# A change to a kernel

A Trainium2 kernel in raw Bass. Each change is traced through the code before it is run; then its result is given, and at the end why.

## The inputs

From the reference program:

~~~python
D_MODEL = 1024
BATCH = 1
SEQ = 128
DEPTH = 1
DEC_BATCH = 1
DEC_SEQ = 1024
PAST_LEN = 128
GRID_W = 64
D_FOURIER = 512
N_FOURIER_GROUPS = 8
FOURIER_GROUP = D_FOURIER // N_FOURIER_GROUPS
D_RWKV = D_MODEL - D_FOURIER
HEAD_SIZE = 64
N_RWKV_HEADS = D_RWKV // HEAD_SIZE
DECAY_LORA = 64
ICLR_LORA = 64
GATE_LORA = 128
D_RWKV_IN = 3 * D_RWKV + 2 * DECAY_LORA + 2 * ICLR_LORA + GATE_LORA
D_IN = D_FOURIER + D_RWKV_IN
D_FF = 2816
N_MOD = 9
RMS_EPS = 1e-6
GN_EPS = 64e-5
kernel_name = 'hybrid_fnet_rwkv7_diffusion_step'
_drawn_inputs = setup_inputs
def setup_inputs(seed: int = 0) -> dict:
    key = jax.random.key(seed)
    ks = jax.random.split(key, 32)
    f32 = jnp.float32
    def nrm(k, shape, s):
        return jax.random.normal(k, shape, f32) * s
    def unif(k, shape, lo, hi):
        return jax.random.uniform(k, shape, f32, lo, hi)
    L = DEPTH
    st_shape = (DEC_BATCH, DEPTH, N_RWKV_HEADS, HEAD_SIZE, HEAD_SIZE)
    return {
        'x_prompt': nrm(ks[0], (BATCH, SEQ, D_MODEL), 1.0),
        'x_sample': nrm(ks[1], (DEC_BATCH, DEC_SEQ, D_MODEL), 1.0),
        'state_fwd': nrm(ks[2], st_shape, 0.5),
        'state_bwd': nrm(ks[3], st_shape, 0.5),
        'c': nrm(ks[4], (DEC_BATCH, D_MODEL), 1.0),
        'c_ctx': nrm(ks[5], (D_MODEL,), 1.0),
        'w_mod': nrm(ks[6], (L, D_MODEL, N_MOD * D_MODEL), 0.5 * D_MODEL ** -0.5),
        'b_mod': nrm(ks[7], (L, N_MOD * D_MODEL), 0.02),
        'norm_g': 1.0 + nrm(ks[8], (L, 3, D_MODEL), 0.05),
        'ffn_w_gate': nrm(ks[9], (L, 2, D_MODEL, D_FF), D_MODEL ** -0.5),
        'ffn_w_up': nrm(ks[10], (L, 2, D_MODEL, D_FF), D_MODEL ** -0.5),
        'ffn_w_down': nrm(ks[11], (L, 2, D_FF, D_MODEL), D_FF ** -0.5),
        'w_in': nrm(ks[12], (L, D_MODEL, D_IN), D_MODEL ** -0.5),
        'shift_mu': unif(ks[13], (L, D_RWKV_IN), 0.2, 0.8),
        'decay_w0': unif(ks[14], (L, 2, D_RWKV), -6.0, -1.0),
        'decay_w2': nrm(ks[15], (L, 2, DECAY_LORA, D_RWKV), 0.5 * DECAY_LORA ** -0.5),
        'iclr_a0': nrm(ks[16], (L, 2, D_RWKV), 0.1),
        'iclr_a2': nrm(ks[17], (L, 2, ICLR_LORA, D_RWKV), 0.5 * ICLR_LORA ** -0.5),
        'gate_g2': nrm(ks[18], (L, GATE_LORA, D_RWKV), GATE_LORA ** -0.5),
        'k_k': 0.85 + nrm(ks[19], (L, D_RWKV), 0.05),
        'k_a': 1.0 + nrm(ks[20], (L, D_RWKV), 0.05),
        'r_k': nrm(ks[21], (L, D_RWKV), 0.1),
        'ln_x_w': 1.0 + nrm(ks[22], (L, D_RWKV), 0.05),
        'ln_x_b': nrm(ks[23], (L, D_RWKV), 0.02),
        'w_out': nrm(ks[24], (L, D_MODEL, D_MODEL), D_MODEL ** -0.5),
        'final_norm': 1.0 + nrm(ks[25], (D_MODEL,), 0.05),
    }
def setup_inputs(seed=0):
    import zlib
    import numpy as np
    out = dict(_drawn_inputs(seed))
    spreads = {}
    factors = {'state_fwd': 8.0, 'state_bwd': 8.0, 'ln_x_w': 8.0, 'ln_x_b': 34.479}
    for name, (base, spread) in spreads.items():
        noise = np.random.default_rng([zlib.crc32(name.encode()), seed]).standard_normal(out[name].shape)
        drawn = base * np.exp(spread * noise) if base else spread * noise
        out[name] = jnp.asarray(drawn.astype(out[name].dtype))
    for name, factor in factors.items():
        out[name] = (out[name] * factor).astype(out[name].dtype)
    return out
~~~

## The kernel

This version passes the check below. Parts that the changes do not touch are left out, as marked.

~~~python
from collections import namedtuple
from contextlib import ExitStack
from itertools import count
import numpy as np
import concourse.bass as bass
from concourse import mybir
ALU = mybir.AluOpType
ACT = mybir.ActivationFunctionType
F32 = mybir.dt.float32
F32R = mybir.dt.float32r
BF16 = mybir.dt.bfloat16
P = 128
D = 1024
KD = D // P
TS = 1024
TP = 128
T = TS + TP
NT = T // P
NC = 3
CW = T // NC
# ... lines 21 to 26 left out
NP = DH // P
HS = 64
NCH = T // HS
SCH = TS // HS
BI = 16
NZ = 15
# ... lines 33 to 40 left out
C_ID, C_MASK, C_ONE, C_BLK, C_CLS, C_OFF = 0, 128, 384, 512, 640, 644
# ... lines 42 to 62 left out
def fresh(name, count=count()):
    return f"{name}{next(count)}"
class Steps:
    def __init__(self, sem, names):
        self.sem, self.names, self.n = sem, list(names), 0
        self.count = {name: i + 1 for i, name in enumerate(self.names)}
        assert len(self.count) == len(self.names)
# ... lines 70 to 73 left out
    def wait(self, eng, name):
        eng.wait_ge(self.sem, self.count[name])
class Stage:
    def __init__(self, nc):
        self.nc, self.sems, self.ctx, self.tag = nc, [], ExitStack(), ""
    def sem(self, name):
        s = self.ctx.enter_context(self.nc.semaphore(name + self.tag))
        self.sems.append(s)
        return s
    def __enter__(self):
        self.ctx.__enter__()
        return self
    def block(self):
        return self.nc.Block()
    def __exit__(self, *a):
        if a[0] is None:
            with self.nc.Block() as block:
                @block.sync
                def _(sp):
                    for s in self.sems:
                        sp.sem_clear(s)
        return self.ctx.__exit__(*a)
# ... lines 96 to 99 left out
def keep_clock(pe, sb, out, columns, n=1):
    for _ in range(n):
# ... lines 102 to 109 left out
def open_stage(nc, io, sb):
    W = NMOD // 3
    with Stage(nc) as st, nc.psum_tensor("op_ps0", [P, 8, 512], F32) as ps, \
            nc.sbuf_tensor("ld_x", [P, NT, D], F32) as xin, nc.sbuf_tensor("ld_p", [P, 2, P], F32) as prow, \
            nc.sbuf_tensor("md_w", [P, W, KD, D], F32) as w, nc.sbuf_tensor("md_c", [P, KD, 32], F32) as cpad, \
            nc.sbuf_tensor("md_sum", [P, 512], F32) as sums, nc.sbuf_tensor("md_q", [P, 2, 16], F32) as quad, \
            nc.sbuf_tensor("md_n", [P, 2, T], F32) as tmp:
# ... lines 117 to 120 left out
        x_in, w_in = [st.sem(f"x_in{t}") for t in range(NT)], [st.sem(f"w_in{n}") for n in range(W)]
# ... lines 122 to 124 left out
        dve_t = Steps(st.sem("dve_s"), ["prm", "bias"] + [f"x{n}" for n in range(0, 2 * NT, 2)] + ["c"] +
                      [name for j in range(W) for name in [f"sum{j}"] + [f"quad{j}_{q}" for q in range(4)] + [f"mod{j}"]] +
                      ["b", "sc", "g", "h"])
        act_t = Steps(st.sem("act_s"), ["c", "c_ctx"] + [f"x{n}" for n in range(1, 2 * NT, 2)])
# ... lines 129 to 134 left out
        with st.block() as block:
            @block.sync
            def _(sp):
                sp.dma_start(sb["cst"][:, :], io["consts"]).then_inc(consts_in, 16)
                for t in range(0, NT):
                    src = io["x_sample"][0, t * P:(t + 1) * P, :] if t * P < TS else io["x_prompt"][0, :, :]
                    sp.dma_start(xin[:, t, :], src).then_inc(x_in[t], 16)
                for j in range(W):
                    sp.dma_start(w[:, j, :, :], wsrc[:, :, j * D:(j + 1) * D]).then_inc(w_in[j], 16)
            @block.gpsimd
            def _(pool):
                pool.memset(cpad[:, :, :], 0.0).then_inc(c_zero, 1)
# ... lines 147 to 171 left out
            def _(pe):
# ... lines 173 to 190 left out
                for j in range(W):
                    pe.wait_ge(w_in[j], 16)
# ... lines 193 to 255 left out
        last = dve.tensor_tensor(m, m, sb["prm"][:, at + i * KD:at + (i + 1) * KD].unsqueeze(2).to_broadcast([P, KD, 2]), ALU.mult)
# ... lines 257 to 259 left out
class Modulation:
    COLS, BLOCKS = 768, 8
    def __init__(self, st, io, sb, tmp, ps):
        flat = tmp.rearrange("p a t -> p (a t)")
        self.sb, self.ps, self.w = sb, ps[:, 0:2 * self.COLS // P], flat[:, 0:self.COLS]
        self.acc = flat[:, self.COLS:3 * self.COLS].rearrange("p (s n) -> p s n", s=2)
        self.src = io["w_mod"].rearrange("l (k p) n -> p (l k) n", p=P)
        self.w_in, self.used, self.summed, self.kept = st.sem("mod_in"), st.sem("mod_used"), st.sem("mod_summed"), st.sem("mod_kept")
        self.steps = Steps(st.sem("mod_fix"), ["b", "sc", "g", "h"])
    def load(self, act, g, k):
        if k or not isinstance(g, int):
            act.wait_ge(self.used, g * (2 * KD) + (2 * k - 2 * KD))
        else:
            act.wait_ge(self.kept, 1)
        act.dma_start(self.w, self.src[:, k, bass.ds(g * self.COLS + (NMOD // 3 * D - self.COLS), self.COLS)]).then_inc(self.w_in, 16)
    def slice(self, dve, g, k, vectors=(0, 1)):
        for s in vectors:
            if s == vectors[0]:
                dve.wait_ge(self.w_in, g * (16 * KD) + (16 * (k + 1) - 16 * KD))
# ... lines 279 to 285 left out
    def sum(self, pe, g, n):
        if n >= 2 * self.COLS // P:
            return
        if n == 0:
            pe.wait_ge(self.used, g * (2 * KD) - 2 * KD)
            pe.wait_ge(self.kept, g - 1)
# ... lines 292 to 296 left out
    def keep(self, dve, g):
        dve.wait_ge(self.summed, g - 1)
        n = self.COLS // P
        dve.tensor_scalar(self.sb["mod"][:, bass.ds(g * n + (NMOD // 3 * KD - 2 * n), n), :],
                          self.ps.rearrange("p (j s) -> p j s", s=2), float(D), None, ALU.mult).then_inc(self.kept, 1)
    def finish(self, dve):
        dve.wait_ge(self.kept, self.BLOCKS + 1)
        finish_modulation(dve, self.sb, self.steps, range(1, 3))
class Stats:
    def __init__(self, st, sb, order, ring, acc, ps):
        self.sb, self.order, self.ring, self.acc, self.ps = sb, order, ring, acc, ps
        rest = [piece for piece in order if piece[1]]
        self.slot = {piece: n % 3 for n, piece in enumerate(rest)}
        self.front = {piece: rest[n - 3] for n, piece in enumerate(rest) if n >= 3}
        self.pe_t = Steps(st.sem("stat_pe"), [f"sum{c}" for c in range(NC)])
        self.act_t = Steps(st.sem("stat_act"), [f"sq{c}_{k}" for c, k in order] + ["root"])
        self.dve_t = Steps(st.sem("stat_dve"), [f"acc{c}_{k}" for c, k in rest] + ["mean", "inv"])
    def square(self, act, c, k):
        if (c, k) in self.front:
            self.dve_t.wait(act, "acc{}_{}".format(*self.front[c, k]))
# ... lines 317 to 342 left out
class Norm:
    def __init__(self, st, sb, i, h_hi, h_lo, nrm, wide, ps, banks):
        self.sb, self.i, self.h_hi, self.h_lo, self.nrm, self.wide, self.ps, self.banks = sb, i, h_hi, h_lo, nrm, wide, ps, banks
        names = lambda name, c: [f"{name}{c}_{k}" for k in range(KD)]
        self.pe_t = Steps(st.sem("norm_pe"), [f"wide{c}" for c in range(NC)])
        self.act_t = Steps(st.sem("norm_act"), [x for c in range(NC) for x in names("hi", c)])
        self.dve_t = Steps(st.sem("norm_dve"), [f"wide{c}" for c in range(NC)] + [x for c in range(NC) for x in self.chunk(c)])
# ... lines 350 to 358 left out
    def ready(self, eng, c):
# ... lines 360 to 365 left out
    def pe(self, pe, chunks=range(NC)):
        for c in chunks:
            self.dve_t.wait(pe, f"wide{c}")
            if self.banks[c] in self.banks[0:c]:
                self.dve_t.wait(pe, f"n{self.banks.index(self.banks[c])}_{KD - 1}")
            for t in range(NC):
                at = (c * NC + t) * P
                last = pe.matmul(self.ps[:, self.banks[c], t * P:(t + 1) * P], self.wide[:, at:at + P],
                                 self.sb["cst"][:, C_ID:C_ID + P], start=True, stop=True)
            self.pe_t.did(f"wide{c}", last)
# ... lines 376 to 384 left out
    def dve_head(self, dve):
        for c in range(NC):
            self.dve_t.did(f"wide{c}", dve.tensor_copy(
                self.wide[:, c * CW:(c + 1) * CW].rearrange("p (t n) -> p t n", t=NC),
                self.sb["inv"][:, c * NC:(c + 1) * NC].unsqueeze(2).to_broadcast([P, NC, P])))
# ... lines 390 to 411 left out
def ffn_stage(nc, io, sb, f, h_hi, h_lo):
    UNITS, RAW = 6, 3
    G0, U0, G1, U1, D0, D1 = range(UNITS)
    x = sb["x"]
    with Stage(nc) as st, nc.psum_tensor(f"ff_ps{f}", [P, 8, 512], F32) as ps, \
            nc.sbuf_tensor(f"ff_raw{f}", [P, RAW, D], F32) as raw, nc.sbuf_tensor(f"ff_whi{f}", [P, UNITS, D], F32R) as w_hi, \
            nc.sbuf_tensor(f"ff_wlo{f}", [P, UNITS, D], F32R) as w_lo, \
            nc.sbuf_tensor(f"ff_s{f}", [P, 4, CW], F32) as buf, nc.sbuf_tensor(f"ff_n{f}", [P, 2, T], F32) as tmp, \
            nc.sbuf_tensor(f"ff_uhi{f}", [P, 2, T], F32R) as hid_hi, nc.sbuf_tensor(f"ff_ulo{f}", [P, 2, T], F32R) as hid_lo:
# ... lines 421 to 440 left out
        with st.block() as block:
            @block.sync
            def _(sp):
                for u in range(RAW):
                    sp.dma_start(unit_dst(raw, u, u), unit_src(0, u)).then_inc(raw_in[u], 16)
                def rest(g):
                    for u in range(RAW, UNITS):
                        sp.wait_ge(w_lo_s, g * UNITS + (u - RAW + 1))
                        sp.dma_start(unit_dst(raw, u, u % RAW), unit_src(g, u)).then_inc(raw_in[u % RAW], 16)
                with sp.Fori(0, GROUPS - 1) as g:
                    rest(g)
                    for u in range(RAW):
                        sp.wait_ge(w_lo_s, g * UNITS + (u + RAW + 1))
                        sp.dma_start(unit_dst(raw, u, u), unit_src(g + 1, u)).then_inc(raw_in[u], 16)
                rest(GROUPS - 1)
            @block.tensor
            def _(pe):
                def group(g, first, last_one=False, rest=None):
                    if first:
                        norm.pe(pe)
                    for t in range(TILES):
                        c, m = t // 2, t % 2
                        cols = slice(c * CW, (c + 1) * CW)
                        for which, base, free, done in ((G0, 0, gate_free, gate_done), (U0, 2, up_free, up_done)):
# ... lines 465 to 476 left out
                            last.then_inc(done, 1)
# ... lines 478 to 560 left out
            def _(dve):
# ... lines 562 to 617 left out
                if rest:
                    dve.sem_inc(rest.kept, 1)
# ... lines 620 to 632 left out
def project_stage(nc, io, sb, h_hi, h_lo, zd, u):
    RAW = 2
    with Stage(nc) as st, nc.psum_tensor("pj_ps", [P, 8, 512], F32) as ps, \
            nc.sbuf_tensor("pj_raw", [P, RAW, D], F32) as raw, nc.sbuf_tensor("pj_whi", [P, 2, D], F32R) as w_hi, \
            nc.sbuf_tensor("pj_wlo", [P, 2, D], F32R) as w_lo, nc.sbuf_tensor("pj_z", [P, 2, T], F32) as z, \
            nc.sbuf_tensor("pj_zo", [P, 2, T], F32) as zo, nc.sbuf_tensor("pj_mu", [P, NZ, 7], F32) as mu, \
            nc.sbuf_tensor("pj_n", [P, 2, T], F32) as tmp:
# ... lines 640 to 649 left out
        def load(sp, i, slot):
            col = (i + NU) * P if not isinstance(i, int) or i < NZ else (i - NZ) * P
            sp.dma_start(raw[:, slot, :].rearrange("p (k n) -> p k n", k=KD), wsrc[:, :, bass.ds(col, P)])\
              .then_inc(raw_in[slot], 16)
        with st.block() as block:
            @block.sync
            def _(sp):
                def store(i, b):
                    sp.wait_ge(shifted, i + 1)
                    dst = zd[bass.ds(i, 1), :, :].rearrange("a p t -> p (a t)")
                    sp.dma_start(dst, zo[:, b, :]).then_inc(z_out[b], 16)
# ... lines 661 to 737 left out
            def _(dve):
# ... lines 739 to 752 left out
                def z_tile(i, b, stored):
# ... lines 754 to 765 left out
                    for n, (dst, src, j) in enumerate(adds):
                        dve.wait_ge(own, i * ADDS + (n + 1))
                        ins = dve.scalar_tensor_tensor(dst, src, m[:, j:j + 1], dst, ALU.mult, ALU.add)
# ... lines 769 to 774 left out
                norm.dve_head(dve)
# ... lines 776 to 783 left out
                        z_tile(i * 2 + b, b, i * 16)
                        lower(i * 2 + (b + 2), b)
# ... lines 786 to 792 stand in the diff
            nc.sbuf_tensor("fo_f", [P, 2, 256], F32) as feat, nc.sbuf_tensor("fo_eo", [P, 2, NP, H], F32) as eo, \
            nc.sbuf_tensor("fo_t", [P, HT, 2, NP, P], F32) as f, nc.sbuf_tensor("fo_fp", [P, NP, 256], F32) as fp, \
            nc.sbuf_tensor("fo_fh", [1, NP, P], F32) as fh, \
            nc.sbuf_tensor("fo_tab", [P, HT, 2, H], F32) as tab, nc.sbuf_tensor("fo_tabp", [P, 2, TP], F32) as tabp, \
            nc.sbuf_tensor("fo_alt", [P, H], F32) as alt, nc.sbuf_tensor("fo_s", [P, NP, H], F32) as sine, \
# ... lines 798 to 803 stand in the diff
                      [f"{n}{j}" for j in range(NP) for n in ("plus", "minus")])
        act_t = Steps(st.sem("act_s"), ["p0", "p1", "h"] + [n for n in TOK if n[0] == "o"] + ["prompt"] +
                      [f"S{j}" for j in range(NP)])
        with st.block() as block:
            @block.sync
            def _(sp):
                sp.dma_start(feat[:, :, :], io["feat"]).then_inc(feat_in, 16)
# ... lines 811 to 817 stand in the diff
                    dve_t.wait(sp, f"minus{j}")
# ... lines 819 to 824 stand in the diff
                for half in range(2):
# ... lines 826 to 870 left out
            def _(dve):
                dve_t.did("zero", dve.memset(eo[:, 1, :, 0:1], 0.0))
                dve_t.did("first", dve.tensor_copy(eo[:, 0, :, 0:1], u[:, :, 0:1]))
                for a, op in enumerate((ALU.add, ALU.subtract)):
                    dve_t.did("eo"[a], dve.tensor_tensor(eo[:, a, :, 1:H], u[:, :, 1:H], u[:, :, TS - 1:H:-1], op))
                for t in range(HT):
                    pe_t.wait(dve, f"e{t}")
                    dve_t.did(f"e{t}", dve.tensor_copy(f[:, t, 0, :, :],
                                                       ps[:, (3 + t) % 8, :].rearrange("p (j n) -> p j n", j=NP)))
                pe_t.wait(dve, "mid")
                dve_t.did("mid", dve.tensor_copy(y[:, :, H:H + 1], ps[:, 4, 0:NP].unsqueeze(2)))
                for j in range(NP):
                    pe_t.wait(dve, f"C{j}")
                    act_t.wait(dve, f"S{j}")
                    dve_t.did(f"plus{j}", dve.tensor_tensor(y[:, j, 0:H], ps[:, j, :], sine[:, j, :], ALU.add))
                    dve_t.did(f"minus{j}", dve.tensor_tensor(y[:, j, TS - 1:H:-1], ps[:, j, 1:H], sine[:, j, 1:H], ALU.subtract))
            @block.scalar
            def _(act):
# ... lines 889 to 899 left out
                act_t.did("prompt", act.activation(y[:, :, TS:T], ps[:, 3, :].rearrange("p (j n) -> p j n", j=NP), ACT.Copy))
# ... lines 901 to 906 stand in the diff
    gate = rw.work[:, 3 * T:4 * T]
    b3 = lambda t: t.rearrange("p (c n) -> p c n", c=NC)
    cols3 = lambda c: slice(c * CW, (c + 1) * CW)
    inv = rw.mp[:, 0, 0:2 * NT]
    par = lambda n: rw.pp[:, PP[n]:PP[n] + 1]
    with Stage(nc) as st, nc.psum_tensor("op_ps", [P, 8, 512], F32) as ps, \
            nc.sbuf_tensor("op_m", [P, MS, T], F32) as m, nc.sbuf_tensor("op_hi", [P, KD, T], F32R) as m_hi, \
            nc.sbuf_tensor("op_lo", [P, KD, T], F32R) as m_lo, nc.sbuf_tensor("op_raw", [P, RAW, D], F32) as raw, \
            nc.sbuf_tensor("op_whi", [P, 2, D], F32R) as w_hi, nc.sbuf_tensor("op_wlo", [P, 2, D], F32R) as w_lo:
        order = [(c, o) for o in range(KD) for c in range(NC)]
        stats = Stats(st, sb, order, rw.work[:, 3 * T:4 * T], rw.work[:, 4 * T:5 * T], ps[:, 0, :])
# ... lines 918 to 920 left out
        act_t = Steps(st.sem("act_s"), ["w0", "sq", "w1", "gate", "m0", "sqrt", "m1", "m2", "m3", "m4", "affine", "m5", "m6", "m7"] +
                      [f"w{o}" for o in range(2, KD)])
        dve_t = Steps(st.sem("dve_s"), ["y", "centre", "w0", "w1", "var", "m0", "inv", "wide", "m1", "m2", "norm0", "norm1", "m3",
                                        "norm2", "m4", "bonus", "m5", "gate", "m6", "m7"] +
# ... lines 925 to 928 left out
        with st.block() as block:
            @block.sync
            def _(sp):
                def load(o):
                    sp.dma_start(raw[:, o % 2, :].rearrange("p (k n) -> p k n", k=KD), wsrc[:, :, o * P:(o + 1) * P])\
                        .then_inc(raw_in[o % 2], 16)
                load(0)
                load(1)
                for k in range(LAST):
                    if k >= MS:
                        dve_t.wait(sp, f"m{k - MS}")
                    sp.dma_start(m[:, k % MS, :], md[k, :, :]).then_inc(m_in[k % MS], 16)
                sp.dma_start(x[:, :, :], xd.rearrange("k p t -> p k t")).then_inc(x_in, 16)
                for o in range(2, KD):
                    dve_t.wait(sp, f"w{o - 2}")
                    load(o)
# ... lines 945 to 1027 left out
            def _(dve):
# ... lines 1029 to 1059 left out
                dve_t.did("bonus", dve.tensor_tensor(y, y, rw.bonus[:, :], ALU.add))
                row(5)
                act_t.wait(dve, "gate")
                dve_t.wait(dve, "bonus")
# ... lines 1064 to 1080 left out
                for c, o in order[-2:]:
                    stats.add(dve, c, o)
# ... lines 1083 to 1101 stand in the diff
        self.bk = sbuf("bk", [P, 2, NCH, 2, HS])
        self.gr = sbuf("gr", [P, 2, 2, NCH, 2 * HS])
# ... lines 1104 to 1116 stand in the diff
        self.sw, self.ai = [[w[:, n * T:(n + 1) * T] for n in (m, m + 1)] for m in (0, 2)]
        self.e1, self.e2 = [[self.work[:, n * T:(n + 1) * T], g[:, m * T:(m + 1) * T]] for n, m in ((3, 4), (4, 5))]
def by_chunk(t):
    return t.rearrange("p (c n) -> p c n", c=NCH)
def reverse(t, d):
    return t[:, ::-1] if d else t
def head_sums(pe, sb, ps, x, tiles=range(NT)):
    for t in tiles:
        last = pe.matmul(ps[:, 2 * t:2 * t + 2], x[:, t * P:(t + 1) * P], sb["cst"][:, C_BLK:C_BLK + P:HS],
                         start=True, stop=True)
# ... lines 1127 to 1129 left out
        last = pe.matmul(ps[:, t * P:(t + 1) * P], wide[:, (c * NC + t) * P:(c * NC + t + 1) * P],
                         sb["cst"][:, C_ID:C_ID + P], start=True, stop=True)
# ... lines 1132 to 1139 left out
PREP_DVE = {3: (("ss_0", "ss_1"), ("kd0_0", )), 4: (("ss_2", ), ("kd0_1", )), 5: ((), ("inv", )), 6: (("wide", ), ()),
            7: (("kd0_2", ), ("scan0_0", )), 8: (("kk_0", ), ("scan0_1", )), 9: (("kk_1", ), ()), 10: (("kk_2", ), ("ak0_0", )),
            11: (("ak0_1", ), ("scan0_2", )), 12: (("ak0_2", ), ()), 13: (("ak1_0", ), ()), 14: (("kd1_0", ), ("ak1_1", )),
# ... lines 1143 to 1149 stand in the diff
        self.act_t = Steps(st.sem("prep_act"), ["kraw", "sq"] + [x for i in range(NCH) for x in self.act_names(i)])
        self.dve_t = Steps(st.sem("prep_dve"), ["pn", "ka1"] + [x for i in range(NCH) for slot in range(2) for x in self.dve_names(i, slot)])
# ... lines 1152 to 1156 left out
    def dve_names(self, i, slot):
        return list(PREP_DVE.get(i, ((), ()))[slot])
    def of(self, name):
        return (self.act_t if name[0] in "wa" else self.dve_t)
    def par(self, name):
        return self.rw.pn[:, PP[name]:PP[name] + 1]
    def sync(self, sp):
        rw, cols = self.rw, bass.ds(self.p * P, P)
# ... lines 1165 to 1171 stand in the diff
        for name in self.items(i):
            n = self.ITEMS.index(name)
# ... lines 1174 to 1181 left out
            else:
                c = int(name[-1])
# ... lines 1184 to 1190 stand in the diff
                    self.dve_t.wait(pe, "wide")
                    last = spread(pe, self.sb, bank, rw.sq[:, :], c)
            self.pe_t.did(name, last)
    def act(self, act, i):
        rw, t = self.rw, self.act_t
        if i == 0:
            act.wait_ge(self.z_in[1], 16)
# ... lines 1198 to 1201 left out
        for name in self.act_names(i):
# ... lines 1203 to 1205 left out
            elif name.startswith("kda"):
                d, c = int(name[3]), int(name[-1])
                cs = slice(c * NCH // NC, (c + 1) * NCH // NC)
# ... lines 1209 to 1211 left out
            else:
                d, c = int(name[1]), int(name[-1])
                self.pe_t.wait(act, name)
                dst = (rw.sw if name[0] == "w" else rw.ai)[d]
                t.did(name, act.activation(dst[:, c * CW:(c + 1) * CW], self.ps[:, self.ITEMS.index(name) % 2, 0:CW],
                                           ACT.Sigmoid, bias=self.par(f"{name[0]}0_{d}")))
    def dve_head(self, dve):
        at, t = PRM["w0"][0], self.dve_t
        t.did("pn", dve.tensor_copy(
            self.rw.pn[:, 0:9].unsqueeze(2),
            self.sb["prm"][:, at:at + 36].rearrange("p (n f) -> p n f", f=4)[:, :, bass.ds(self.p, 1)]))
        t.wait(dve, "pn")
        t.did("ka1", dve.tensor_scalar(self.par("one_ka"), self.par("k_a"), -1.0, 1.0, ALU.mult, ALU.add))
    def dve(self, dve, i, slot):
        rw, t = self.rw, self.dve_t
        for name in self.dve_names(i, slot):
# ... lines 1228 to 1250 left out
            else:
                self.act_t.wait(dve, f"w{d}_{c}")
# ... lines 1253 to 1305 stand in the diff
    G1 = 2 * NG
    rows_of = [slice(HS * h, HS * h + HS) for h in range(2)]
    work, ident = rw.work, sb["cst"][:, C_ID:C_ID + P]
    rkv = rw.rkv[:, :, :].rearrange("p n t -> p (n t)")
    raw = [by_chunk(work[:, d * T:(d + 1) * T]) for d in range(2)]
    zs = raw
    lane = lambda n: work[0:LANES, 2 * T + n * 512:2 * T + (n + 1) * 512].rearrange("p (k i j) -> p k i j", k=2, i=BI)
# ... lines 1313 to 1318 left out
    y, yb, rows = rw.y[:, :], work[:, 2 * T:3 * T], rw.kk[:, :]
    cols = lambda t, c: t[:, c * CW:(c + 1) * CW]
    norm_inv = rw.mp[:, 0, 0:2 * NT]
    par = lambda n: rw.pp[:, PP[n]:PP[n] + 1]
    order = [list(range(SCH, NCH)) + list(range(SCH)), list(range(NCH - 1, SCH - 1, -1)) + list(range(SCH - 1, -1, -1))]
    NPC = NCH - SCH
# ... lines 1325 to 1358 left out
    dve_t = Steps(st.sem("dve_s"), dve_names)
    act_t = Steps(st.sem("act_s"), act_names)
# ... lines 1361 to 1365 left out
    spe_t = Steps(st.sem("spe_s"), [x for i in range(NCH) for x in (f"S{i}_0", f"S{i}_1", *[f"Y{i - 1}"] * (i > 0), f"M{i}",
                                                              *["st"] * (i == NPC + 1))] + [f"Y{NCH - 1}"])
    sdve_t = Steps(st.sem("sdve_s"), ["zero"] + [x for i in range(NCH) for x in
                                                 [f"S{i}_0", f"S{i}_1"] + [f"M{i}_0", f"M{i}_1"]])
    sact_t = Steps(st.sem("sact_s"), [x for i in range(NCH) for x in [f"Y{i}"] + ["st"] * (i == NPC)])
    spool_t = Steps(st.sem("spool_s"), [f"mp{i}_{d}" for i, d in SD])
    prep = Prep(st, io, sb, rw, zd, p + 1, ps[:, 6:8, :]) if more else None
# ... lines 1373 to 1377 left out
    def sync(sp):
# ... lines 1379 to 1382 left out
        def there(d):
            act_t.wait(sp, name("n", d, NB - 1))
            sp.dma_start(flat(nd, d), work[:, d * T:(d + 1) * T]).then_inc(n_out[d], 16)
            sp.wait_ge(n_out[d], 16)
            dve_t.wait(sp, "y" if done else "R0")
            for h, b in HB:
                sp.dma_start(lanes(ni[d], h, b), blocks(nd[d], h, b)).then_inc(n_in[d], 16)
        def back(d):
            dve_t.wait(sp, f"minus{d}_{BI - 2}")
            for h, b in HB:
                sp.dma_start(blocks(ud[d], h, b), lanes(wi[d], h, b)).then_inc(u_out[d], 16)
            dve_t.wait(sp, f"t{d}")
            for h, b in HB:
                sp.dma_start(blocks(utd[d], h, b), lanes(wit[d], h, b)).then_inc(t_out[d], 16)
            act_t.wait(sp, "iP1")
            sp.wait_ge(t_out[d], 16 * len(HB))
            sp.dma_start(xt[d].rearrange("p c n -> p (c n)"), flat(utd, d)).then_inc(t_in[d], 16)
            sp.wait_ge(u_out[d], 16 * len(HB))
            sp.dma_start(x[d].rearrange("p c n -> p (c n)"), flat(ud, d)).then_inc(u_in[d], 16)
# ... lines 1402 to 1410 left out
        sp.dma_start(rw.g2[:, :], io["gate_g2"][0][:, bass.ds(p * P, P)]).then_inc(g_in, 16)
        if done:
            dve_t.wait(sp, name("gate", 0, NC - 1))
            sp.dma_start(md[bass.ds(p + (NP - 1), 1), :, :].rearrange("a p t -> p (a t)"), y).then_inc(y_out, 16)
        if more:
# ... lines 1416 to 1418 left out
            for sem in prep.z_in + prep.w_in:
# ... lines 1420 to 1432 left out
    def gpsimd(pool):
        both = work[0:LANES, 2 * T + 1024:2 * T + 2048]
        dve_t.wait(pool, "y" if done else "R0")
# ... lines 1436 to 1441 left out
        for i, d in SD:
# ... lines 1443 to 1447 left out
            spool_t.did(f"mp{i}_{d}", pool.tensor_scalar(rw.mp[:, d, :], old(i, d), rw.pc[:, d, c:c + 1], None, ALU.mult))
    def tensor(pe):
# ... lines 1450 to 1460 left out
                        pe_t.did(name(k, d, 2 * q + h), ins)
# ... lines 1462 to 1468 stand in the diff
            out = ps[:, n % 8, :]
# ... lines 1470 to 1598 left out
    def finish(eng, tr, k, d, q, copy, neg):
# ... lines 1600 to 1614 left out
        elif k == "s":
            if done:
                eng.wait_ge(front.out_s, 32)
# ... lines 1618 to 1634 left out
    def vector(dve):
# ... lines 1636 to 1665 left out
        def invert(d, a, b):
            for r in range(a, b):
# ... lines 1668 to 1676 left out
                shape = [LANES, 2, rows.stop - rows.start, cs.stop - cs.start]
# ... lines 1678 to 1695 left out
        def both(d):
            if d == 1 and done:
# ... lines 1698 to 1703 left out
            for q in range(1, 2 * NB, 2):
                finish(dve, dve_t, "u", d, q, dve.tensor_copy, lambda o, i: dve.tensor_scalar(o, i, -1.0, None, ALU.mult))
# ... lines 1706 to 1711 stand in the diff
            write(d, 0)
        write(0, 1)
        receive(0)
        if done:
            front.sact_t.wait(dve, f"Y{NCH - 1}")
# ... lines 1717 to 1755 left out
        if done:
# ... lines 1757 to 1760 left out
                did(name("bonus", 0, c), dve.tensor_tensor(cols(y, c), cols(y, c), cols(rw.bonus, c), ALU.add))
            for c in range(NC):
                dve_t.wait(dve, name("bonus", 0, c))
# ... lines 1764 to 1772 left out
        did("pp", dve.tensor_copy(rw.pp[:, :], rw.pn[:, :]))
        sdve_t.did("zero", dve.memset(rw.m[:, 0, :, :], 0.0))
        if more:
            dve_t.wait(dve, "pp")
            prep.dve_head(dve)
        for i in range(NCH):
# ... lines 1779 to 1783 left out
            if more:
                prep.dve(dve, i, 0)
            for d in range(2):
# ... lines 1787 to 1789 left out
                spool_t.wait(dve, f"mp{i}_{d}")
                sdve_t.did(f"M{i}_{d}", dve.scalar_tensor_tensor(new, ps[:, 4, d * HS:(d + 1) * HS], rw.pc[:, d, c:c + 1],
                                                                rw.mp[:, d, :], ALU.mult, ALU.add))
# ... lines 1793 to 1800 stand in the diff
        def drain(k, d):
# ... lines 1802 to 1805 left out
        if not done:
# ... lines 1807 to 1816 left out
        if done:
# ... lines 1818 to 1840 left out
        if more:
            prep.act(act, 0)
        for i in range(NCH):
# ... lines 1844 to 1853 left out
            if more and i + 1 < NCH:
                prep.act(act, i + 1)
                if i + 1 == NCH - 1:
                    behind.powers(act, 0)
    return Programs(powers, sync, gpsimd, tensor, vector, scalar, spe_t, sdve_t, sact_t, prep, out_s)
# ... lines 1859 to 1870 stand in the diff
            def _(pool):
                for pair in pairs[1:]:
# ... lines 1873 to 1900 stand in the diff
            nc.sbuf_tensor("ou_y", [P, NT, D], F32) as rows, nc.sbuf_tensor("ou_g", [P, KD, P], F32) as gain:
# ... lines 1902 to 1904 left out
        with st.block() as block:
            @block.tensor
            def _(pe):
                for n in range(2 * NT):
                    t, half = n // 2, n % 2
                    if n < 2:
                        pe.wait_ge(gains, half + 1)
                    if n >= RING:
                        pe.wait_ge(copied[half], (n - RING) // 2 + 1)
                    for k in range(4):
                        last = pe.matmul(ps[:, n % RING, k * P:(k + 1) * P], sb["x"][:, half * 4 + k, t * P:(t + 1) * P],
                                         gain[:, half * 4 + k, :], start=True, stop=True)
                    last.then_inc(turned, 1)
            @block.vector
            def _(dve):
                ident = sb["cst"][:, C_ID:C_ID + P]
                for half in range(2):
                    ks = slice(half * 4, half * 4 + 4)
                    dve.tensor_tensor(gain[:, ks, :], ident.unsqueeze(1).to_broadcast([P, 4, P]),
                                      sb["prm"][:, at + half * 4:at + half * 4 + 4].unsqueeze(2).to_broadcast([P, 4, P]),
                                      ALU.mult).then_inc(gains, 1)
                for t in range(NT):
                    dve.wait_ge(turned, 2 * t + 1)
                    dve.tensor_scalar(rows[:, t, 0:512], ps[:, 2 * t % RING, :], sb["inv"][:, t:t + 1], None, ALU.mult)\
                       .then_inc(copied[0], 1)
            @block.scalar
            def _(act):
                for t in range(NT):
                    act.wait_ge(turned, 2 * t + 2)
                    act.activation(rows[:, t, 512:1024], ps[:, (2 * t + 1) % RING, :], ACT.Copy, scale=sb["inv"][:, t:t + 1])\
                       .then_inc(copied[1], 1)
            @block.sync
            def _(sp):
                for t in range(NT):
                    sp.wait_ge(copied[0], t + 1)
                    sp.wait_ge(copied[1], t + 1)
                    dst = io["y_sample"][0, t * P:(t + 1) * P, :] if t * P < TS else io["y_prompt"][0, :, :]
                    sp.dma_start(dst, rows[:, t, :]).then_inc(stored, 16)
                sp.wait_ge(stored, 16 * NT)
def program(nc, io, upto=99):
    with ExitStack() as ctx:
        def keep(name, shape, dt=F32):
            return ctx.enter_context(nc.sbuf_tensor(name, shape, dt))
        sb = {"cst": keep("cst", [P, NCST]), "prm": keep("prm", [P, NPRM]), "mod": keep("mod", [P, NMOD * KD, 2]),
              "bmod": keep("bmod", [P, NMOD * KD]), "inv": keep("inv", [P, NT]), "cs": keep("cs", [P, KD, 2])}
# ... lines 1950 to 1964 stand in the diff
                with nc.sbuf_tensor("h2_hi", [P, KD, T], F32R) as h_hi, nc.sbuf_tensor("h2_lo", [P, KD, T], F32R) as h_lo:
                    ffn_stage(nc, io, sb, 1, h_hi, h_lo)
# ... lines 1967 to 1969 left out
def kernel(**inputs):
# ... lines 1971 to 1976 left out
    io = {name: nc.dram_tensor(name, a.shape, mybir.dt.from_np(a.dtype), kind="ExternalInput").ap()
          for name, a in arrays.items()}
    for name, shape in OUTPUTS:
        io[name] = nc.dram_tensor(name, shape, F32, kind="ExternalOutput").ap()
# ... lines 1981 to 1983 left out
~~~

## The check

Each version is built for the chip and then run in the instruction-level simulator with its race detector on. The run must end, and the outputs must be finite and agree with the reference within bounds. A version can fail by a data race, a semaphore race, a deadlock, NaN or inf, wrong values, a read of memory that it has not written, or a refusal by the build. The simulator fills memory that was never written with NaN and refuses most reads of bytes that still belong to an earlier tile.

## Change 1, to the kernel above

~~~diff
--- before.py
+++ after.py
@@ -786,7 +786,7 @@
                 z_tile(LAST, LAST % 2, 16 * PAIRS)
                 for n in range(2 * PAIRS + 2, TILES):
                     lower(n, n % 2)
-def fourier_stage(nc, io, sb, u, md, xd):
+def fourier_stage(nc, io, sb, u, md, xd, rw, zd, cleared):
     H = TS // 2
     HT = H // P
     with Stage(nc) as st, nc.psum_tensor("fo_ps", [P, 8, 512], F32) as ps, \
@@ -798,6 +798,7 @@
             nc.sbuf_tensor("fo_y", [P, NP, T], F32) as y:
         feat_in, tabp_in, alt_in, y_out = st.sem("feat_in"), st.sem("tabp_in"), st.sem("alt_in"), st.sem("y_out")
         tab_in, x_out = st.sem("tab_in"), st.sem("x_out")
+        lora_in, weights_in, zeros, zeros_out = st.sem("lora_in"), st.sem("weights_in"), st.sem("zeros"), st.sem("zeros_out")
         TOK = [f"{a}{t}" for a in "eo" for t in range(HT)]
         pe_t = Steps(st.sem("pe_s"), ["p0", "p1", "h"] + TOK + ["prompt", "mid"] + [f"{n}{j}" for j in range(NP) for n in "SC"])
         dve_t = Steps(st.sem("dve_s"), ["zero", "first", "e", "o"] + [n for n in TOK if n[0] == "e"] + ["mid"] +
@@ -811,7 +812,13 @@
                 sp.dma_start(tabp[:, :, :], io["dft_p"]).then_inc(tabp_in, 16)
                 sp.dma_start(alt[:, :], io["alternate"]).then_inc(alt_in, 16)
                 sp.dma_start(tab[:, :, :, :], io["dft_s"].rearrange("(t p) a n -> p t a n", p=P)).then_inc(tab_in, 16)
+                sp.dma_start(rw.lora[:, :, :], zd[NZ - 3:NZ, :, :].rearrange("k p t -> p k t")).then_inc(lora_in, 16)
+                for dst, name in ((rw.w2, "decay_w2"), (rw.a2, "iclr_a2")):
+                    sp.dma_start(dst[:, :], io[name][0].rearrange("d i n -> (d i) n")[:, 0:P]).then_inc(weights_in, 16)
                 sp.dma_start(xd.rearrange("k p t -> p k t"), sb["x"][:, :, :]).then_inc(x_out, 16)
+                sp.wait_ge(zeros, 1)
+                for dram in cleared:
+                    sp.dma_start(dram[0:P * T].rearrange("(p t) -> p t", t=T), rw.work[:, 0:T]).then_inc(zeros_out, 16)
                 act_t.wait(sp, "prompt")
                 dve_t.wait(sp, "mid")
                 for j in range(NP):
@@ -819,6 +826,11 @@
                     sp.dma_start(md[j, :, :], y[:, j, :]).then_inc(y_out, 16)
                 sp.wait_ge(y_out, 16 * NP)
                 sp.wait_ge(x_out, 16)
+                sp.wait_ge(weights_in, 32)
+                sp.wait_ge(zeros_out, 16 * len(cleared))
+            @block.gpsimd
+            def _(pool):
+                pool.memset(rw.work[:, 0:T], 0.0).then_inc(zeros, 1)
             @block.tensor
             def _(pe):
                 pe.wait_ge(feat_in, 16)
@@ -901,6 +913,9 @@
                 for j in range(NP):
                     pe_t.wait(act, f"S{j}")
                     act_t.did(f"S{j}", act.activation(sine[:, j, :], ps[:, 4 + j, :], ACT.Copy))
+                act.wait_ge(lora_in, 16)
+                act.activation(rw.lora[:, 0, :], rw.lora[:, 0, :], ACT.Tanh)
+                act.activation(rw.lora[:, 2, :], rw.lora[:, 2, :], ACT.Sigmoid)
 def output_stage(nc, io, sb, rw, md, xd):
     RAW, MS, LAST = 2, 4, KD - 1
     x, y, yb, wide, c2 = sb["x"], rw.y[:, :], rw.work[:, 2 * T:3 * T], rw.work[:, 0:T], rw.work[:, T:2 * T]
@@ -1083,19 +1098,23 @@
                 stats.mean(dve)
                 stats.inverse(dve)
 class Rwkv:
-    def __init__(self, nc, ctx, last):
-        def sbuf(name, shape, dt=F32):
-            return ctx.enter_context(nc.sbuf_tensor("rw_" + name, shape, dt))
+    def __init__(self, nc, last):
         def kept(name, shape):
             return last.enter_context(nc.sbuf_tensor("rw_" + name, shape, F32, side="right"))
         self.lora = kept("lora", [P, 3, T])
+        self.w2, self.a2, self.g2 = kept("w2", [P, P]), kept("a2", [P, P]), kept("g2", [P, P])
+        self.pp = kept("pp", [P, 10])
+        self.bonus = kept("bonus", [P, T])
+        self.work = kept("work", [P, 6144])
+        self.mp = kept("mp", [P, 2, HS])
+        self.y = kept("y", [P, T])
+    def others(self, nc, ctx):
+        def sbuf(name, shape, dt=F32):
+            return ctx.enter_context(nc.sbuf_tensor("rw_" + name, shape, dt))
         self.reset = sbuf("reset", [P, T], BF16)
-        self.w2, self.a2, self.g2 = sbuf("w2", [P, P]), sbuf("a2", [P, P]), kept("g2", [P, P])
-        self.pp = kept("pp", [P, 10])
         self.pn = sbuf("pn", [P, 10])
         self.kk = sbuf("kk", [P, T])
         self.sq = sbuf("sq", [P, T])
-        self.bonus = kept("bonus", [P, T])
         self.inv = sbuf("inv", [P, 2 * NT])
         self.rkv = sbuf("rkv", [P, 3, T])
         self.ar = sbuf("ar", [P, 2, 2, T])
@@ -1104,13 +1123,10 @@
         self.bt = sbuf("bt", [P, 2, NCH, P])
         self.sv = sbuf("sv", [P, 2, 2, NCH, HS])
         wt = sbuf("wt", [P, 2, 2, NCH, HS])
-        self.work = kept("work", [P, 6144])
         self.pc = sbuf("pc", [P, 2, NCH])
         self.m = sbuf("m", [P, 2, 2, HS])
-        self.mp = kept("mp", [P, 2, HS])
         self.m0 = sbuf("m0", [P, 2, HS])
         self.st = sbuf("st", [P, 2, HS])
-        self.y = kept("y", [P, T])
         w = wt[:, :, :, :, :].rearrange("p d h c n -> p (d h c n)")
         g = self.gr[:, :, :, :, :].rearrange("p d h c n -> p (d h c n)")
         self.x, self.xt = [[by_chunk(w[:, n * T:(n + 1) * T]) for n in (m, m + 1)] for m in (0, 2)]
@@ -1143,7 +1159,8 @@
             15: (("kd1_1", ), ("ak1_2", )), 16: (("kd1_2", ), ("scan1_0", )), 17: (("scan1_1", ), ("scan1_2", ))}
 class Prep:
     ITEMS = [name for i in sorted(PREP_PE) for name in PREP_PE[i]]
-    def __init__(self, st, io, sb, rw, zd, p, ps):
+    def __init__(self, st, io, sb, rw, zd, p, ps, weights=True):
+        self.weights = weights
         self.io, self.sb, self.rw, self.zd, self.p, self.ps = io, sb, rw, zd, p, ps
         self.z_in, self.w_in = [st.sem(f"z_in{n}") for n in range(3)], [st.sem(f"w_in{n}") for n in range(2)]
         self.pe_t = Steps(st.sem("prep_pe"), self.ITEMS)
@@ -1165,7 +1182,7 @@
         for n in (1, 0, 2):
             sp.dma_start(rw.rkv[:, n, :], self.zd[bass.ds(self.p + NP * n, 1), :, :].rearrange("a p t -> p (a t)"))\
               .then_inc(self.z_in[n], 16)
-        for dst, name, sem in ((rw.w2, "decay_w2", self.w_in[0]), (rw.a2, "iclr_a2", self.w_in[1])):
+        for dst, name, sem in ((rw.w2, "decay_w2", self.w_in[0]), (rw.a2, "iclr_a2", self.w_in[1])) * self.weights:
             sp.dma_start(dst[:, :], self.io[name][0].rearrange("d i n -> (d i) n")[:, cols]).then_inc(sem, 16)
     def pe(self, pe, i):
         rw = self.rw
@@ -1184,7 +1201,8 @@
                 if name[0] in "wa":
                     d, which = int(name[1]), "wa".index(name[0])
                     rows = slice(HS * d, HS * d + HS)
-                    pe.wait_ge(self.w_in[which], 16)
+                    if self.weights:
+                        pe.wait_ge(self.w_in[which], 16)
                     last = pe.matmul(bank[:, 0:CW], (rw.w2, rw.a2)[which][rows, :], rw.lora[rows, which, c * CW:(c + 1) * CW],
                                      start=True, stop=True)
                 else:
@@ -1253,53 +1271,12 @@
                 ins = dve.tensor_tensor_scan(reverse(rw.sw[d][:, cols], d), rw.reset[:, 0:CW], reverse(rw.sw[d][:, cols], d), 0.0,
                                              ALU.mult, ALU.add)
             t.did(name, ins)
-def rw_first(nc, io, sb, rw, zd, cleared):
-    with Stage(nc) as st, nc.psum_tensor(fresh("f_ps"), [P, 2, 512], F32) as ps:
-        lora_in, lora_s, ones = st.sem("lora_in"), st.sem("lora_s"), st.sem("ones")
-        zeros, zeros_out = st.sem("zeros"), st.sem("zeros_out")
-        prep = Prep(st, io, sb, rw, zd, 0, ps)
-        with st.block() as block:
-            @block.sync
-            def _(sp):
-                sp.dma_start(rw.lora[:, :, :], zd[NZ - 3:NZ, :, :].rearrange("k p t -> p k t")).then_inc(lora_in, 16)
-                prep.sync(sp)
-                sp.wait_ge(zeros, 1)
-                for dram in cleared:
-                    sp.dma_start(dram[0:P * T].rearrange("(p t) -> p t", t=T), rw.work[:, 0:T]).then_inc(zeros_out, 16)
-                for sem in prep.z_in + prep.w_in:
-                    sp.wait_ge(sem, 16)
-                sp.wait_ge(zeros_out, 16 * len(cleared))
-            @block.gpsimd
-            def _(pool):
-                pool.memset(rw.work[:, 0:T], 0.0).then_inc(zeros, 1)
-            @block.tensor
-            def _(pe):
-                pe.wait_ge(lora_s, 1)
-                for i in range(NCH):
-                    prep.pe(pe, i)
-            @block.scalar
-            def _(act):
-                act.wait_ge(lora_in, 16)
-                act.activation(rw.lora[:, 0, :], rw.lora[:, 0, :], ACT.Tanh)
-                act.activation(rw.lora[:, 2, :], rw.lora[:, 2, :], ACT.Sigmoid).then_inc(lora_s, 1)
-                for i in range(NCH):
-                    prep.act(act, i)
-            @block.vector
-            def _(dve):
-                dve.memset(rw.reset[:, :], 1.0).then_inc(ones, 1)
-                dve.wait_ge(ones, 1)
-                dve.memset(rw.reset[:, ::HS], 0.0).then_inc(ones, 1)
-                dve.wait_ge(ones, 2)
-                prep.dve_head(dve)
-                for i in range(NCH):
-                    for slot in range(2):
-                        prep.dve(dve, i, slot)
 def diagonal(dram, h):
     step = BI * T + BI
     v = dram[h * HS * T:h * HS * T + HS // BI * step].rearrange("(b q) -> b q", q=step)[:, 0:BI * T]
     return v.rearrange("b (i c n) -> b i c n", i=BI, n=HS)[:, :, :, 0:BI]
 Programs = namedtuple("Programs", "powers sync gpsimd tensor vector scalar spe_t sdve_t sact_t prep out_s")
-def rw_pair(st, ps, io, sb, rw, zd, md, nd, ud, utd, p, front):
+def rw_pair(st, ps, io, sb, rw, zd, md, nd, ud, utd, p, front, ready):
     done, more = front is not None, p + 1 < NP
     GC, NU = 3, 6
     NG, NB, LANES = NCH // GC, NCH // NU, 2 * 2 * NCH
@@ -1462,7 +1439,10 @@
         if done:
             front.sact_t.wait(pe, f"Y{NCH - 1}")
             front.sdve_t.wait(pe, f"M{NCH - 1}_1")
-            front.prep.act_t.wait(pe, f"w1_{NC - 1}")
+        else:
+            for sem in ready.z_in:
+                pe.wait_ge(sem, 16)
+        ready.act_t.wait(pe, f"w1_{NC - 1}")
         for n, (k, d, q) in enumerate(jobs):
             if n >= 8:
                 copied(pe, *jobs[n - 8])
@@ -1706,6 +1686,9 @@
         if done:
             front.spe_t.wait(dve, f"Y{NCH - 1}")
             front.sdve_t.wait(dve, f"M{NCH - 1}_1")
+        else:
+            for sem in ready.z_in:
+                dve.wait_ge(sem, 16)
         for d in range(2):
             ends(d)
             read(d)
@@ -1793,8 +1776,7 @@
             if more:
                 prep.dve(dve, i, 1)
     def powers(act, d):
-        if done:
-            front.prep.dve_t.wait(act, f"scan{d}_{NC - 1}")
+        ready.dve_t.wait(act, f"scan{d}_{NC - 1}")
         act_t.did(f"P{d}", act.activation(rw.e1[d], rw.sw[d], ACT.Exp, scale=-DECAY))
         act_t.did(f"iP{d}", act.activation(rw.e2[d], rw.sw[d], ACT.Exp, scale=DECAY))
     def scalar(act, behind):
@@ -1859,12 +1841,15 @@
 def rw_pairs(nc, io, sb, rw, zd, md, nd, ud, utd):
     with Stage(nc) as st, nc.psum_tensor(fresh("g_ps"), [P, 8, 512], F32) as ps:
         pairs = [None]
+        st.tag = "_first"
+        first, ones = Prep(st, io, sb, rw, zd, 0, ps[:, 6:8, :], weights=False), st.sem("ones")
         for p in range(NP):
             st.tag = f"_{p}"
-            pairs.append(rw_pair(st, ps, io, sb, rw, zd, md, nd, ud, utd, p, pairs[-1]))
+            pairs.append(rw_pair(st, ps, io, sb, rw, zd, md, nd, ud, utd, p, pairs[-1], pairs[-1].prep if p else first))
         with st.block() as block:
             @block.sync
             def _(sp):
+                first.sync(sp)
                 for pair in pairs[1:]:
                     pair.sync(sp)
             @block.gpsimd
@@ -1873,28 +1858,35 @@
                     pair.gpsimd(pool)
             @block.tensor
             def _(pe):
+                for i in range(NCH):
+                    first.pe(pe, i)
                 for pair in pairs[1:]:
                     pair.tensor(pe)
             @block.vector
             def _(dve):
+                dve.memset(rw.reset[:, :], 1.0).then_inc(ones, 1)
+                dve.wait_ge(ones, 1)
+                dve.memset(rw.reset[:, ::HS], 0.0).then_inc(ones, 1)
+                dve.wait_ge(ones, 2)
+                first.dve_head(dve)
+                for i in range(NCH):
+                    for slot in range(2):
+                        first.dve(dve, i, slot)
                 for pair in pairs[1:]:
                     pair.vector(dve)
             @block.scalar
             def _(act):
+                for i in range(NCH):
+                    first.act(act, i)
                 for pair, behind in zip(pairs[1:], pairs[2:] + [None]):
                     pair.scalar(act, behind)
-def rwkv(nc, io, sb, zd, md, last):
-    with ExitStack() as ctx:
-        rw = Rwkv(nc, ctx, last)
-        nd, ud, utd = ([nc.dram_tensor(f"{n}_dram{d}", [P * T + HS], F32).ap() for d in range(2)] for n in ("n", "u", "ut"))
-        rw_first(nc, io, sb, rw, zd, ud + utd)
-        rw_pairs(nc, io, sb, rw, zd, md, nd, ud, utd)
-    return rw
-def mixer(nc, io, sb, zd, md, xd):
+def mixer(nc, io, sb, zd, md, xd, last, cleared):
     with nc.sbuf_tensor("mx_u", [P, NP, T], F32) as u:
         with nc.sbuf_tensor("h1_hi", [P, KD, T], F32R) as h_hi, nc.sbuf_tensor("h1_lo", [P, KD, T], F32R) as h_lo:
             project_stage(nc, io, sb, h_hi, h_lo, zd, u)
-        fourier_stage(nc, io, sb, u, md, xd)
+        rw = Rwkv(nc, last)
+        fourier_stage(nc, io, sb, u, md, xd, rw, zd, cleared)
+    return rw
 def out_stage(nc, io, sb):
     RING = 8
     with Stage(nc) as st, nc.psum_tensor("ou_ps", [P, RING, 512], F32) as ps, \
@@ -1950,15 +1942,19 @@
         zd = nc.dram_tensor("z_dram", [NZ, P, T], F32).ap()
         md = nc.dram_tensor("mixed_dram", [KD, P, T], F32).ap()
         xd = nc.dram_tensor("x_dram", [KD, P, T], F32).ap()
-        with nc.sbuf_tensor("x", [P, KD, T], F32) as x:
-            sb["x"] = x
-            open_stage(nc, io, sb)
-            with nc.sbuf_tensor("h0_hi", [P, KD, T], F32R) as h_hi, nc.sbuf_tensor("h0_lo", [P, KD, T], F32R) as h_lo:
-                ffn_stage(nc, io, sb, 0, h_hi, h_lo)
-            mixer(nc, io, sb, zd, md, xd)
+        nd, ud, utd = ([nc.dram_tensor(f"{n}_dram{d}", [P * T + HS], F32).ap() for d in range(2)] for n in ("n", "u", "ut"))
         with ExitStack() as again:
             with ExitStack() as last:
-                rw = rwkv(nc, io, sb, zd, md, last)
+                with nc.sbuf_tensor("x", [P, KD, T], F32) as x:
+                    sb["x"] = x
+                    open_stage(nc, io, sb)
+                    with nc.sbuf_tensor("h0_hi", [P, KD, T], F32R) as h_hi, \
+                            nc.sbuf_tensor("h0_lo", [P, KD, T], F32R) as h_lo:
+                        ffn_stage(nc, io, sb, 0, h_hi, h_lo)
+                    rw = mixer(nc, io, sb, zd, md, xd, last, ud + utd)
+                with ExitStack() as left:
+                    rw.others(nc, left)
+                    rw_pairs(nc, io, sb, rw, zd, md, nd, ud, utd)
                 sb["x"] = again.enter_context(nc.sbuf_tensor("x_again", [P, KD, T], F32))
                 output_stage(nc, io, sb, rw, md, xd)
             if upto >= 3:
~~~

### Trace

1. Hunks in order.
 - `fourier_stage` gains `rw, zd, cleared` and four semaphores.
 - Its sync queue loads `rw.lora` from `zd`, loads `rw.w2` and `rw.a2`, and stores zeros from `rw.work[:, 0:T]` to the cleared DRAM. Two end waits are added.
 - Its pool queue clears `rw.work`. Its scalar queue ends with Tanh and Sigmoid on `rw.lora`.
 - `Rwkv` splits into right-side kept tensors and `others`.
 - `Prep` gets `weights`, which drops its two weight loads and their PE waits.
 - `rw_first` goes. Its PE, DVE and ACT loops open the block of `rw_pairs`, using `ps[:, 6:8, :]`.
 - `rw_pair` takes `ready`. PE and DVE of pair 0 wait on `ready.z_in`; PE waits on `w1_2` and `powers` on `scan{d}_2` for every pair.
 - `program` moves the DRAM tensors up and nests `x` inside `last`.

2. Space in the Fourier stage, per partition. NP is 4, T 1152, H 512, HT 4.
 - Kept: lora 13824, three weights 1536, pp 40, bonus 4608, work 24576, mp 512, y 4608, in all 49704 bytes.
 - Local: feat 2048, eo 16384, f 16384, fp 4096, fh 2048, tab 16384, tabp 1024, alt 2048, sine 8192, y 18432, in all 87040.
 - `x` is 36864 and `u` 18432. The sum is 192040. The usable size is about 208 KiB, or 212992.
 - The remainder is about 20 KB for `cst`, `prm`, `mod`, `bmod`, `inv` and `cs`. `mod` takes 576 and `bmod` 288. NCST and NPRM are not printed, but the printed offsets (`C_OFF` 644) suggest a few KB.
 - `h1_hi` and `h1_lo` close before `Rwkv(nc, last)`. In the pairs, `x` has closed before `rw.others`, so that set matches the earlier one.

3. Names. `others` uses `self.work` and `self.gr`: the first is set in `__init__`, the second above its use. `rw.reset`, `rw.pn` and `rw.rkv` come from `others`, which runs before `rw_pairs`. The Fourier stage touches only `lora`, `w2`, `a2` and `work`, all kept. Each name exists before use.

4. Is `zd[NZ - 3:NZ]` complete when the Fourier stage reads it? The final waits of the projection are left out. Its stores increment `z_out[b]`, and `Stage.__exit__` runs `sp.sem_clear(s)` on that semaphore. A store still in flight at that clear would have been a semaphore race in the passing version, so the increments must have landed first. The Trainium skill, on DMA, states that the full increment means the data has landed.

5. Zeros. Pool runs `memset(...).then_inc(zeros, 1)`, sync waits for 1 and stores four times (two `ud`, two `utd`), then waits `16 * len(cleared)` = 64. No Fourier operand lies in `rw.work`. The weights make 2 × 16 = 32, met by `sp.wait_ge(weights_in, 32)`. Only totals are waited for, so sharing one semaphore does no harm.

6. Lora. ACT waits `lora_in` at 16, then rewrites slices 0 and 2, which are disjoint. Neither activation increments anything; the removed `lora_s` was what PE waited on. Does PE in `rw_pairs` see finished bytes? The block ends between them. Passing `rw_first` ended its DVE loop on `scan1_2` with nothing printed in that block waiting for it, and the pair's ACT consumed it in the next block with no wait when `done` was false. A block end therefore orders completion here, and `first.pe` follows two such ends.

7. Waits lost with `rw_first`: `lora_s`, `zeros`, `zeros_out`, `w_in`, `z_in`, and the block end between preparation and pair 0. The first four are replaced, by the Fourier block and its end waits. For `z_in`, ACT waits `z_in[1]`, and PE and DVE now wait all three at 16. `first.sync` issues three loads, one per semaphore, so each reaches exactly 16.

8. PSUM. `first` alternates banks 6 and 7; the pair's jobs start at `ps[:, n % 8, :]`. PE first waits `ready.act_t` for `w1_2`. Since ACT completes in FIFO order, earlier ACT reads are covered. Earlier DVE readers of these banks (`ss_`, `kk_`) precede reuse inside `prep.pe`, whose bank waits are left out but serve pairs 1 to 3 identically. Pair 1's preparation on these banks follows pair 0's jobs on the same PE queue; the copy-out waits before it are partly unseen.

9. Powers. `P0` reads `rw.sw[0]` after `scan0_2`, `P1` after `scan1_2`. For p = 0 the old code skipped this wait; now it holds for every pair. For p > 0, `ready` equals `pairs[-1].prep`, the same object as `front.prep`.

10. Does DVE in pair 0 read its own preparation results without a wait? The Trainium skill, on VectorE, warns that program order does not make a same-engine read-after-write safe. For p > 0, `front.sdve_t` at `M17_1` covers all but `scan1_1` and `scan1_2`. For p = 0 only `z_in` is waited directly.
 - If `ends(0)` waits on `P0`, it covers DVE up to `scan0_2` (trip 11, slot 1). That includes `kk_2` (trip 10), `kd0_2` (trip 7) and the `pn` and `ka1` columns.
 - `ak0_2` (trip 12, slot 0) comes later. After it DVE issues `ak1_*`, `kd1_*` and `scan1_*`, so several instructions lie between it and any reader. `write(0, 0)` could read it ahead of `P1`.
 - For d = 1, `P1` covers everything.
 - The bodies of `ends`, `read` and `write` are left out. Whether `write(0, 0)` reads `ak0`, and on which wait, cannot be settled from the print.

11. Overwrites across the lost boundary. `rw.pp` is copied from `rw.pn`, then pair 1's `dve_head` rewrites `pn`; ACT's bias reads precede `P0` in its queue, and DVE has passed pair 0's phases by then. `there(d)` writes `nd` only after an ACT step. The `g2` load has no earlier reader. Pool's writes to `work` wait for `R0`. Pair 1's DMA over `w2`, `a2` and `rkv` is guarded by left-out lines that already order it after pair 0's use, which follows `first.pe` on the PE queue.

12. Semaphore names carry `_first`, so they stay distinct. `first` adds eight and `ones` one, far fewer than a pair adds. No cycle appears: `first` waits only on its DMAs and its own engines, and no pair precedes it in any queue.

13. Weighing. No certain fault is found. The riskiest place is DVE's read of `ak0_2` in pair 0, now without a block end; its wait is not printed, and a data race there is the main alternative. The other risky accesses close: `rw.lora` by the block end, `rkv` by `pe.wait_ge(sem, 16)` and `dve.wait_ge(sem, 16)`, banks 6 and 7 by `ready.act_t.wait(pe, f"w1_{NC - 1}")`. The forecast is a pass.

Verdict before the run: it passes the check (chance of passing: 72 in 100).

### Result

The version failed with a data race.

~~~text
RaceCondition: Single-core race (core 0)
READ(rw_bk) without proper synchronization with prior op WRITE(rw_bk) which is DVE instruction #1074, but this READ is only synchronized with DVE instructions through #1073.
Prior Instruction I-12761 : DVE TensorTensor wait:S[prep_act_first]>=7 out=[dt.float32@rw_bk_set+1536:[[4608, 128], [128, 6], [1, 64]]] in=[dt.float32@rw_wt_set+3072:[[4608, 128], [1, 384]], dt.float32@rw_kk_set+768:[[1152, 128], [1, 384]]] op=AluOpType.mult  update:S[prep_dve_first]++1
Current Instruction I-12791 : DVE TensorTensor wait:S[act_s_0]>=2 out=[dt.float32@rw_bk_set:[[4608, 128], [128, 18], [1, 64]]] in=[dt.float32@rw_bk_set:[[4608, 128], [128, 18], [1, 64]], dt.float32@rw_work_set+4608:[[6144, 128], [1, 1152]]] op=AluOpType.mult  update:S[dve_s_0]++1
~~~

## Trying a fix

Step 10 found this. I-12761 is `ak0_2`, DVE #1074, writing chunks 12 to 17 of `rw_bk`. I-12791 waits `act_s_0` >= 2, behind `scan0_2`, so it is covered only through #1073. A `scan1_2` wait mends DVE, and PE too, which lacks one for pair 0.

~~~diff
--- before.py
+++ after.py
@@ -1443,4 +1443,5 @@
             for sem in ready.z_in:
                 pe.wait_ge(sem, 16)
+            ready.dve_t.wait(pe, f"scan1_{NC - 1}")
         ready.act_t.wait(pe, f"w1_{NC - 1}")
         for n, (k, d, q) in enumerate(jobs):
@@ -1690,4 +1691,5 @@
             for sem in ready.z_in:
                 dve.wait_ge(sem, 16)
+            ready.dve_t.wait(dve, f"scan1_{NC - 1}")
         for d in range(2):
             ends(d)
~~~

`scan1_2` is the last name of `prep_dve_first`, so its full count covers `ak0_2` and every other preparation step on DVE. Both new waits follow the whole first preparation in their queues, so no cycle arises, and no later increment exists. Space is unchanged. The remaining risk is a second race hidden behind this one, likely where left-out lines relied on the former block end. Chance of passing: 82 in 100.

The patched version passed the check.

The run confirms that the two waits remove the race; the patched version was not run on a chip. The DVE wait cures the fault for the check. The PE wait rests on a guess at left-out jobs, and no printed line shows PE needing it. It is likely more order than needed. It gives up any overlap of pair 0's PE jobs with DVE's preparation after `w1_2`.

## Why change 1 failed

The rule: an earlier write by DVE counts for a later DVE read only through a wait or an explicit drain, or a block end. Before the change the block end after `rw_first` ordered this read; pairs with `done` wait for `M{NCH - 1}_1`.

A chip is likely unharmed (not run): twelve named DVE steps stand between write and read, and the Trainium skill's VectorE page measured that one intervening DVE op removes the stale read.

On a chip. Only the checker objects to this; by the code and the pages no harm to the result on a chip follows (not run).

The trace in hindsight. Step 10 reached the exact place but left it open, so "Step 10 found this" in the try says too much. It noted that "several instructions lie between it and any reader", and step 13 still forecast a pass. Distance on a queue is no order to the race detector, and the page cited in step 10 says that program order does not make such a read safe.

Step 7 listed the block end between preparation and pair 0 among the lost orders, but named a replacement only for the waits, not for it. The printed asymmetry answered it: the `done` branch on DVE has a wait covering the preparation up to `scan1_1`, while the new `else` branch waits only for DMA.

The space sums of step 2 and the eight semaphores of step 12 recount correctly. Step 10 was wrong that `M17_1` leaves out `scan1_1`: that step is slot 0 of trip 17, and `prep.dve(dve, i, 0)` is issued before `M{i}_{d}`, so only `scan1_2` is left out.

To carry over. When a block end is removed and two phases join, find for each value that the first phase writes and the second uses the semaphore wait that orders the last write before that use, on the same engine too; a wait on a middle step, passed on through another engine, covers only the steps up to that one.
